# A change to a kernel

A Trainium2 kernel in raw Bass. Each change is traced through the code before it is run; then its result is given, and at the end why.

## The inputs

From the reference program:

~~~python
D_MODEL = 1024
BATCH = 1
SEQ = 512
DEPTH = 2
N_MIXERS = 3
N_A = len(range(0, DEPTH, N_MIXERS))
N_B = len(range(1, DEPTH, N_MIXERS))
N_C = len(range(2, DEPTH, N_MIXERS))
N_SUBLAYERS = 3
N_MOD = 3
CONV_WIDTH = 31
N_HEADS = 16
HEAD_DIM = D_MODEL // N_HEADS
Q_BLOCK = 128
POOL_WINDOWS = (2, 4, 8, 16)
POOL_GROUPS = len(POOL_WINDOWS)
POOL_GROUP_DIM = D_MODEL // POOL_GROUPS
D_FF = ((8 * D_MODEL // 3 + 127) // 128) * 128
EPS = 1e-6
kernel_name = "hybrid_conv_stickbreak_pool_macaron"
_drawn_inputs = setup_inputs
def setup_inputs(seed: int = 0) -> dict:
    key = jax.random.key(seed)
    ks = jax.random.split(key, 26)
    n = lambda k, shape, s: jax.random.normal(k, shape, jnp.float32) * s
    D, F, G = D_MODEL, D_FF, POOL_GROUP_DIM
    return {
        "x": n(ks[0], (BATCH, SEQ, D), 1.0),
        "c": n(ks[1], (BATCH, D), 1.0),
        "cond_w": n(ks[2], (D, D), D ** -0.5),
        "cond_b": n(ks[3], (D,), 0.02),
        "ada_w": n(ks[4], (DEPTH, D, N_SUBLAYERS * N_MOD * D), 0.1 * D ** -0.5),
        "ada_b": n(ks[5], (DEPTH, N_SUBLAYERS * N_MOD * D), 0.02),
        "norm_g": 1.0 + n(ks[6], (DEPTH, N_SUBLAYERS, D), 0.02),
        "ffn_w1": n(ks[7], (DEPTH, 2, D, F), D ** -0.5),
        "ffn_w3": n(ks[8], (DEPTH, 2, D, F), D ** -0.5),
        "ffn_w2": n(ks[9], (DEPTH, 2, F, D), F ** -0.5),
        "a_w_in": n(ks[10], (N_A, D, 2 * D), D ** -0.5),
        "a_b_in": n(ks[11], (N_A, 2 * D), 0.02),
        "a_dw": n(ks[12], (N_A, CONV_WIDTH, D), CONV_WIDTH ** -0.5),
        "a_dw_b": n(ks[13], (N_A, D), 0.02),
        "a_ln_g": 1.0 + n(ks[14], (N_A, D), 0.02),
        "a_ln_b": n(ks[15], (N_A, D), 0.02),
        "a_w_out": n(ks[16], (N_A, D, D), D ** -0.5),
        "a_b_out": n(ks[17], (N_A, D), 0.02),
        "b_w_qkv": n(ks[18], (N_B, D, 3 * D), D ** -0.5),
        "b_q_g": 1.0 + n(ks[19], (N_B, HEAD_DIM), 0.02),
        "b_k_g": 1.0 + n(ks[20], (N_B, HEAD_DIM), 0.02),
        "b_w_o": n(ks[21], (N_B, D, D), D ** -0.5),
        "p_w": n(ks[22], (N_C, POOL_GROUPS, G, G), G ** -0.5),
        "p_b": n(ks[23], (N_C, POOL_GROUPS, G), 0.02),
        "p_scale": 1.0 + n(ks[24], (N_C, D), 0.1),
    }
def setup_inputs(seed=0):
    import zlib
    import numpy as np
    out = dict(_drawn_inputs(seed))
    spreads = {}
    factors = {'cond_b': 8.0,
     'a_b_in': 4.394,
     'a_ln_g': 4.194,
     'a_ln_b': 4.71,
     'a_b_out': 2.816,
     'b_q_g': 8.0,
     'b_k_g': 22.63}
    for name, (base, spread) in spreads.items():
        noise = np.random.default_rng([zlib.crc32(name.encode()), seed]).standard_normal(out[name].shape)
        drawn = base * np.exp(spread * noise) if base else spread * noise
        out[name] = __import__('jax').numpy.asarray(drawn.astype(out[name].dtype))
    for name, factor in factors.items():
        out[name] = (out[name] * factor).astype(out[name].dtype)
    return out
~~~

## The kernel

This version passes the check below. Parts that the changes do not touch are left out, as marked.

~~~python
from contextlib import ExitStack
import numpy as np
import concourse.bass as bass
from concourse import mybir
F32 = mybir.dt.float32
F32R = mybir.dt.float32r
U32 = mybir.dt.uint32
ALU = mybir.AluOpType
ACT = mybir.ActivationFunctionType
P = 128
S = 512
D = 1024
F = 2816
KD = D // P
# ... lines 15 to 17 left out
PB = [5] * KD
TV = [W - 4 * b for b in PB]
# ... lines 20 to 29 left out
SLAB = KD * 2 * P
DOWN = HF * P
GW = 512
# ... lines 33 to 35 left out
N_UP = [0, 50, 88, 142]
N_DOWN = [n + KF for n in N_UP]
N_CONV = N_DOWN[0] + 2 * KD
N_OUT = N_CONV + KD
N_QKV = N_DOWN[2] + 2 * KD
N_WO = N_QKV + 12
assert N_UP[1] == N_OUT + 4 and N_UP[2] == N_DOWN[1] + 2 * KD and N_UP[3] == N_WO + 4
VEC = {}
_at = 0
for _name, _n in (("norm_g", 6 * KD), ("ada_b", 2 * 9 * KD), ("cond_b", KD), ("c", KD), ("b_in", 2 * KD),
                  ("dw_b", KD), ("ln_g", KD), ("ln_b", KD), ("b_out", KD), ("qk_g", 2)):
# ... lines 47 to 61 stand in the diff
        def sb(name, shape, dt=F32):
            return ctx.enter_context(nc.sbuf_tensor(name, shape, dt))
        def sem(name):
            return ctx.enter_context(nc.semaphore(name))
        x = sb("x", [P, KD, S])
        with nc.sbuf_tensor("stk0", [P, 6, S], F32R) as stk0:
            pass
        act_tmp = sb("act_tmp", [P, 2, S])
        with nc.sbuf_tensor("sq_tmp", [P, 2, S], F32) as sq_tmp:
            pass
        parts = sb("parts", [P, 2, S], F32R)
        ss = sb("ss", [P, S])
        ada_acc = sb("ada_acc", [P, GW])
        fac_hi, fac_lo = parts[:, 0, :], parts[:, 1, :]
        ident = sb("ident", [P, P])
        ones = sb("ones", [P, P])
# ... lines 78 to 81 left out
        e_pre = sb("e_pre", [P, KD])
        e_col = sb("e_col", [P, KD])
# ... lines 84 to 91 left out
        w0 = sb("w0", [P, 2, SLAB], F32R)
        raw = [raw0, None]
        wsp = [w0, None]
        with ExitStack() as scope:
            def ov(name, shape, dt=F32):
                return scope.enter_context(nc.sbuf_tensor(name, shape, dt))
            raw[1] = ov("raw1", [P, SLAB])
            wsp[1] = ov("w1", [P, 2, SLAB], F32R)
            ada_raw = ov("ada_raw", [P, 4, GW])
            g_hi = ov("g_hi", [P, KF, S], F32R)
            g_lo = ov("g_lo", [P, KF, S], F32R)
        with ExitStack() as scope:
            ov("pad_h", [P, 4 * SLAB + 2 * KF * S])
            h_hi = ov("h_hi", [P, KD, S], F32R)
# ... lines 106 to 112 stand in the diff
            u = ov("u", [P, 2, S + W - 1])
            v_odd = ov("v_odd", [P, S])
# ... lines 115 to 150 left out
        ps = ctx.enter_context(nc.psum_tensor("ps", [P, 8, S], F32))
        pair = [[ps[:, 0, :], ps[:, 1, :]], [ps[:, 2, :], ps[:, 3, :]]]
        down_ps = [ps[:, 4, :], ps[:, 5, :]]
        row = ps[:, 6, :]
        ada_ps = ps[:, 7, 0:8]
        ada_rows = ps[:, 7, 0:P].rearrange("p (n r) -> p n r", n=4)
        ada_t = ps[:, 7, P:2 * P]
        mean_row = ps[:, 7, :]
        pivot_row = ps[:, 6, :]
        ln_sq, ln_sum = ps[:, 4, 0:4], ps[:, 0, 0:4]
        pivot_ps = ps[:, 7, 0:4]
        pivot_col, off_sq = st[:, 24:28], st[:, 28:32]
# ... lines 163 to 169 stand in the diff
        con_s = sem("con_in")
        out_s = sem("out_written")
        ones_done = sem("ones_done")
        hi_done = sem("hi_done")
        lo_done = sem("lo_done")
# ... lines 175 to 181 stand in the diff
        e_done = sem("e_done")
        sq_done = sem("sq_done")
        ss_step = sem("ss_step")
# ... lines 185 to 194 left out
        gs_done = sem("gs_done")
# ... lines 196 to 206 left out
        bias_done = sem("bias_done")
        fac_kept = sem("fac_kept")
        u0_done = sem("u0_done")
        h_done = sem("h_done")
        h_odd_done = sem("h_odd_done")
# ... lines 212 to 260 left out
        def vcol(name, i, n=1):
            return vec[:, VEC[name] + i:VEC[name] + i + n]
        def mod(layer, sub, which, i=0, n=KD):
            at = ((layer * 3 + sub) * 3 + which) * KD + i
            return mods[:, at:at + n]
# ... lines 266 to 272 left out
        def restack(queue, c, groups):
# ... lines 274 to 277 left out
            for g in groups:
                for j in range(4):
                    at = TV[c] + PB[c] * j
                    queue.dma_start(u_blk[32 * j:32 * j + 32, c % 2, g, 0:n],
                                    u[32 * g:32 * g + 32, c % 2, at:at + n]).then_inc(ublk_s[c % 2], 16)
# ... lines 283 to 287 left out
            return 6 * m
        def entry(m):
# ... lines 290 to 295 stand in the diff
            return (sq_tmp if c % 4 >= 2 else act_tmp)[:, c % 2, :]
        @block.sync
        def _(sp):
            def load(n, src, cols=SLAB):
                if n >= 2:
                    sp.wait_ge(lo_done, n - 1)
                sp.dma_start(raw[n % 2][:, 0:cols], src).then_inc(raw_s[n % 2], 16)
# ... lines 303 to 311 left out
            def ffn_loads(j):
                nb = Q_BODIES[j]
# ... lines 314 to 323 left out
                for lo_i, hi_i in ((1, 7), (7, KD)) if j == 0 else ((1, KD),):
                    with sp.Fori(lo_i, hi_i) as i:
                        for s in range(2):
                            sp.wait_ge(lo_done, N_DOWN[j] + 2 * i - 1 + s)
                            sp.dma_start(raw[s][:, 0:DOWN], down_in[2 * KD * j + 2 * i + s, :, :]) \
                                .then_inc(raw_s[s], 16)
                        if hi_i == 7:
# ... lines 331 to 349 stand in the diff
            sp.wait_ge(x_done, KD)
            sp.dma_start(dw[:, :, :], dw_in).then_inc(dw_s, 16)
            sp.dma_start(dw_blk[:, :], dwb_in).then_inc(dw_s, 16)
            for c in range(KD):
                load(N_CONV + c + 2, mix_in[c + 2, :, :])
                restack(sp, c, (0, 1))
# ... lines 356 to 372 left out
            for c in range(KD):
                at, s_in = stk[c % 2], stk_s[c % 2]
# ... lines 375 to 399 left out
        def _(pool):
            pool.memset(eps_col, EPS).then_inc(ones_done, 1)
            pool.memset(ones[:, :], 1.0).then_inc(ones_done, 1)
            def squares(m, c):
                if c == 0 or c == KD - 1:
                    return
                pool.wait_ge(sq_done, KD * m + c + 1)
                if c > 1:
                    pool.wait_ge(ss_step, ss_steps(m) + c - 1)
                a = sq_tmp[:, 0, :] if c == 1 else ss[:, :]
                pool.tensor_tensor(ss[:, :], a, sq_tmp[:, c % 2, :], ALU.add).then_inc(ss_step, 1)
            def h_odds(m):
                for c in range(1, KD, 2):
# ... lines 413 to 420 stand in the diff
            h_odds(1)
            def v_add(c):
# ... lines 423 to 470 left out
        def _(act):
            def hi(n, cols=SLAB):
                act.wait_ge(raw_s[n % 2], 16 * (n // 2 + 1))
                if n >= 2:
                    act.wait_ge(slab_done, n - 1)
                act.activation(wsp[n % 2][:, 0, 0:cols], raw[n % 2][:, 0:cols], ACT.Copy).then_inc(hi_done, 1)
# ... lines 477 to 484 left out
            def root(m):
# ... lines 486 to 490 left out
                act.activation(st[:, 4:8], row[:, 0:4], ACT.Sqrt, bias=eps_col, scale=1.0 / D) \
                    .then_inc(sqrt_done, 1)
            def entry_high(m, c):
                if c == 0:
                    act.wait_ge(gs_done, (m if m < 2 else m - 1) + 1)
                act.activation(entry(m)[0][:, c, :], x[:, c, :], ACT.Copy, scale=gs[:, c:c + 1]).then_inc(ehi_done, 1)
# ... lines 497 to 503 stand in the diff
                            act.wait_ge(slab_done, FIRST[m] + 1)
                    shift = mod(layer, sub, 0, c, 1)
                    if c % 2:
                        act.activation(t_buf(c), t_buf(c), ACT.Identity, bias=shift).then_inc(hsum_done, 1)
                        act.wait_ge(hsum_done, h_odd_parts(m) + c // 2 + 1)
                        act.activation(h_hi[:, c, :], t_buf(c), ACT.Copy).then_inc(hhi_done, 1)
                    else:
                        act.activation(h_hi[:, c, :], t_buf(c), ACT.Identity, bias=shift).then_inc(hhi_done, 1)
# ... lines 512 to 521 stand in the diff
                    act.activation(tmp, pair[s][0], ACT.Silu).then_inc(silu_done, 1)
                act.wait_ge(g_full, KF * j + 2 * i + s + 1)
                act.activation(g_hi[:, 2 * i + s, :], tmp, ACT.Copy).then_inc(ghi_done, 1)
                if split:
                    act.wait_ge(raw_s[s], 16 * (N_UP[j] // 2 + 2) + 16 * i)
                    act.activation(wsp[s][:, 0, :], raw[s][:, :], ACT.Copy).then_inc(hi_done, 1)
            def ffn(j, m, nxt, last=False):
                nb = Q_BODIES[j]
# ... lines 530 to 539 left out
                for d in range(KD):
# ... lines 541 to 543 left out
                    elif not last:
                        hi(nxt)
                    if not last:
                        square(m, d, x[:, d, :], x_done, KD * max(0, m - 2) + d + 1)
                        entry_high(m, d)
                if not last:
                    hi(nxt + 1)
# ... lines 551 to 562 stand in the diff
            root(1)
            h_his(1, 0, 1)
            def distance(c):
                act.wait_ge(cen_done, c + 1)
# ... lines 567 to 574 stand in the diff
                    act.activation(act_tmp[:, c % 2, :], pair[c % 2][1], ACT.Sigmoid, bias=vcol("b_in", KD + c)) \
                        .then_inc(sig_done, 1)
                if c < KD - 1:
                    hi(N_CONV + c + 2)
# ... lines 579 to 680 left out
        def _(dve):
            def lo(n, cols=SLAB):
# ... lines 683 to 713 stand in the diff
            def factor(m):
                vv, sd, y0, y1 = st[:, 0:4], st[:, 4:8], st[:, 8:12], st[:, 16:20]
                if m == 2:
                    dve.wait_ge(stat_done, m + 1)
                    dve.wait_ge(off_step, 3)
                    dve.scalar_tensor_tensor(out=vv, in0=ln_sq, scalar=1.0 / D, in1=off_sq, op0=ALU.mult,
                                             op1=ALU.subtract).then_inc(vec_step, 1)
                    centre(2)
                    dve.wait_ge(sqrt_done, m + 1)
                else:
                    dve.wait_ge(sqrt_done, m + 1)
                    dve.tensor_scalar(vv, row[:, 0:4], 1.0 / D, EPS, ALU.mult, ALU.add).then_inc(vec_step, 1)
                dve.reciprocal(y0, sd).then_inc(vec_step, 1)
                dve.wait_ge(vec_step, 4 * m + 2)
                dve.tensor_tensor(y1, y0, y0, ALU.mult).then_inc(vec_step, 1)
                dve.wait_ge(vec_step, 4 * m + 3)
                dve.scalar_tensor_tensor(out=y1, in0=y1, scalar=-0.5, in1=vv, op0=ALU.mult, op1=ALU.mult) \
                    .then_inc(vec_step, 1)
                dve.wait_ge(vec_step, 4 * m + 4)
                dve.scalar_tensor_tensor(out=sd, in0=y1, scalar=1.5, in1=y0, op0=ALU.add, op1=ALU.mult) \
                    .then_inc(fac_step, 1)
                dve.wait_ge(fac_step, m + 1)
                dve.tensor_copy(st_r[:, :], sd).then_inc(facr_step, 1)
                for part in range(2):
                    if part == 1:
                        dve.tensor_tensor(y0, sd, f32(st_r[:, :]), ALU.subtract).then_inc(facr_step, 1)
                    dve.wait_ge(facr_step, 2 * m + part + 1)
                    dve.tensor_tensor(
                        (fac_hi, fac_lo)[part].rearrange("p (c m) -> p c m", c=4),
                        ident[:, :].rearrange("p (c m) -> p c m", c=1).broadcast_to((P, 4, P)),
# ... lines 744 to 750 stand in the diff
            def entry_low(m, c):
                dve.wait_ge(ehi_done, KD * ENTRY[m] + c + 1)
                e = entry(m)
                dve.scalar_tensor_tensor(out=e[1][:, c, :], in0=x[:, c, :], scalar=gs[:, c:c + 1],
                                         in1=f32(e[0][:, c, :]), op0=ALU.mult, op1=ALU.subtract).then_inc(elo_done, 1)
            def shift_sums(m):
                n = FIRST[m]
                dve.wait_ge(raw_s[0], 16 * (n // 2 + 1))
                for k in range(KD):
                    src, w = raw[0][:, 2 * k * P:2 * (k + 1) * P], mod(*MODS[m], 0, k, 1)
                    if k == 0:
                        dve.tensor_scalar(shift_acc, src, w, None, ALU.mult).then_inc(shift_step, 1)
                    else:
                        dve.wait_ge(shift_step, KD * ENTRY[m] + k)
                        dve.scalar_tensor_tensor(out=shift_acc, in0=src, scalar=w, in1=shift_acc, op0=ALU.mult,
                                                 op1=ALU.add).then_inc(shift_step, 1)
            def keep_bias(m):
                dve.wait_ge(bias_sum, ENTRY[m] + 1)
                if m == 1:
                    for b in range(2):
                        dve.tensor_tensor(b0[:, b:b + 1], bias_ps[:, b:b + 1], vcol("b_in", KD * b), ALU.add) \
                            .then_inc(bias_done, 1)
                    dve.drain().then_inc(bias_done, 1)
                else:
                    dve.tensor_copy(b0[:, :], bias_ps).then_inc(bias_done, 1)
            def first_factor(m, dst, src):
                if src is pair[0][0] or src is pair[0][1]:
                    dve.wait_ge(slab_done, FIRST[m] + 1)
# ... lines 779 to 793 stand in the diff
                        elif b >= 4:
                            dve.wait_ge(h_done, h_parts(m) + b // 2 - 1)
                        dve.scalar_tensor_tensor(out=t_buf(b), in0=x[:, b, :], scalar=gs[:, b:b + 1],
                                                 in1=row, op0=ALU.mult, op1=ALU.mult).then_inc(t_done, 1)
                    dve.wait_ge(hhi_done, KD * m + c + 1)
# ... lines 799 to 806 stand in the diff
                dve.wait_ge(gate_done, k)
            def x_add(d, src):
                dve.scalar_tensor_tensor(out=x[:, d, :], in0=src, scalar=gt[:, d:d + 1], in1=x[:, d, :],
                                         op0=ALU.mult, op1=ALU.add).then_inc(x_done, 1)
            def up_step(j, i, s, ada, split=True, take=True, first=None):
# ... lines 812 to 818 stand in the diff
                    dve.wait_ge(silu_done, f + 1)
                    dve.wait_ge(u0_done, 2 * ENTRY[first] + 2)
                    dve.scalar_tensor_tensor(out=tmp, in0=up_tmp[1], scalar=b0[:, 1:2], in1=tmp, op0=ALU.add,
                                             op1=ALU.mult).then_inc(g_full, 1)
                else:
                    dve.wait_ge(silu_done, f + 1)
                    dve.tensor_tensor(tmp, tmp, pair[s][1], ALU.mult).then_inc(g_full, 1)
                dve.wait_ge(ghi_done, f + 1)
                dve.tensor_tensor(g_lo[:, 2 * i + s, :], tmp, f32(g_hi[:, 2 * i + s, :]),
                                  ALU.subtract).then_inc(g_done, 1)
                if split:
                    dve.wait_ge(hi_done, n + 3)
                    dve.tensor_tensor(wsp[s][:, 1, :], raw[s][:, :], f32(wsp[s][:, 0, :]), ALU.subtract) \
                        .then_inc(lo_done, 1)
                else:
                    lo(N_DOWN[j] + s, DOWN)
                if ada:
                    q = Q_FFN[j] + i
                    if s == 0 and take:
                        ada_take(q - 1)
                    dve.wait_ge(ada_s, 16 * (2 * q - 11 + s))
# ... lines 840 to 851 stand in the diff
                            up_step(j, i, s, True)
                if nb < 10:
                    with dve.Fori(max(nb, 1), 10) as i:
                        for s in range(2):
                            up_step(j, i, s, False)
# ... lines 857 to 863 left out
                for d in range(KD):
# ... lines 865 to 876 left out
                    if j == 0 and 1 <= d <= 6:
# ... lines 878 to 881 left out
                        ada_half(q, s, ada_raw, ada_acc[:, :])
                if nb == 11:
                    ada_take(Q_FFN[j] + 10 if j else Q_DOWN + 2)
                if m:
                    entry_low(m, KD - 1)
# ... lines 887 to 908 stand in the diff
                b = slice(32 * j, 32 * j + 32)
                dve.tensor_copy(eye_blk[b, :], ident[b, b]).then_inc(eye_done, 1)
# ... lines 911 to 918 left out
            def taps(c, lo_t, hi_t):
                for t in range(lo_t, hi_t):
                    src = u[:, c % 2, t:t + S]
                    w = dw[:, c, t:t + 1]
                    dst = v[:, c, :] if t % 2 == 0 else v_odd[:, :]
# ... lines 924 to 936 left out
            def from_pivot(c):
                dve.wait_ge(pivot_done, 1)
                dve.wait_ge(v_done, c + 1)
                dve.scalar_tensor_tensor(out=prod[:, c, :], in0=pivot_row, scalar=-1.0 / (PIVOT * P), in1=v[:, c, :],
                                         op0=ALU.mult, op1=ALU.add).then_inc(cen_done, 1)
            first_factor(1, prod[:, 0, :], pair[0][1]).then_inc(u0_done, 1)
            first_factor(1, prod[:, 1, :], pair[0][0]).then_inc(u0_done, 1)
            for c in range(KD):
                dve.wait_ge(sig_done, c + 1)
                if c >= 2:
                    dve.wait_ge(ublk_s[c % 2], 256 * (c // 2))
# ... lines 948 to 954 stand in the diff
                dve.wait_ge(u_done, c + 1)
                taps(c, 0, 1)
                if c < KD - 1:
                    lo(N_CONV + c + 2)
# ... lines 959 to 1137 left out
        def _(pe):
# ... lines 1139 to 1142 left out
            def two_chunks(slot, banks, m=None, between=None, at_k=2):
                w = wsp[slot]
                for k in range(KD):
                    if k == at_k and between:
                        between()
                    at = [slice((2 * k + b) * P, (2 * k + b + 1) * P) for b in range(2)]
# ... lines 1149 to 1162 left out
                    for b in range(2):
                        last = pe.matmul(banks[b], w[:, 0, at[b]], h_lo[:, k, :], start=False, stop=(k == KD - 1),
                                         skip_group_check=True)
                return last
            def first_slab(m):
                hi_, lo_ = entry(m)
                w = wsp[0]
                if m in (3, 6):
                    pe.wait_ge(x_done, KD * (m - 2) + KD - 2)
# ... lines 1172 to 1180 stand in the diff
                        at = slice((2 * k + b) * P, (2 * k + b + 1) * P)
                        last = triple(pair[0][b], w[:, 0, at], w[:, 1, at], hi_[:, k, :], lo_[:, k, :],
                                      k == 0, k == KD - 1)
                    if k < KD - 1:
                        last.then_inc(e_used, 1)
                return last
            def bias_sums(m):
                pe.wait_ge(shift_step, KD * (ENTRY[m] + 1))
                if m in (1, 4):
                    pe.wait_ge(mod_done, (Q_DOWN + 2 if m == 1 else Q_FFN[1] + 10) + 1)
                for b in range(2):
                    last = pe.matmul(bias_ps[:, b:b + 1], shift_acc[:, b * P:(b + 1) * P], ones[:, 0:1], start=True,
                                     stop=True, skip_group_check=True)
                last.then_inc(bias_sum, 1)
            def two_chunks_in_turn(slot, banks):
                w = wsp[slot]
                for b in range(2):
                    for k in range(KD):
                        at = slice((2 * k + b) * P, (2 * k + b + 1) * P)
# ... lines 1200 to 1205 left out
            def sums(m):
                def add(src, first, sem_):
                    for c in range(4):
                        last = pe.matmul(row[:, c:c + 1], src[:, c * P:(c + 1) * P], ones[:, 0:1],
                                         start=(first and c == 0), stop=not first, skip_group_check=True)
                    if sem_ is not None:
                        last.then_inc(sem_, 1)
                pe.wait_ge(ss_step, ss_steps(m) + 6)
                add(ss, True, None)
                pe.wait_ge(sq_done, KD * m + KD)
                add(sq_tmp[:, 1, :], False, stat_done)
            def spread(m):
                pe.wait_ge(rdiag_done, 2 * m + 1)
                pe.matmul(row, ones_r[:, :], fac_hi, start=True, stop=False)
                pe.wait_ge(rdiag_done, 2 * m + 2)
                pe.matmul(row, ones_r[:, :], fac_lo, start=False, stop=True).then_inc(row_done, 1)
            def ada_reduce(q):
                pe.wait_ge(ada_step, 8 * q + (STEP0 - 40))
                for b in range(4):
                    last = pe.matmul(ada_rows[32 * b:32 * b + 32, :, :], ones[:, 0:32],
# ... lines 1226 to 1250 stand in the diff
                reduce_ = (lambda: ada_reduce(Q_FFN[j] + i - 1)) if ada and s == 1 else None
# ... lines 1252 to 1263 stand in the diff
                            up_step(j, i, s, None, True)
                if nb < 11:
                    with pe.Fori(nb + 1, 11) as i:
                        for s in range(2):
                            up_step(j, i, s, None, False)
                with pe.Fori(0, KD // 2) as i:
                    for s in range(2):
                        for half in range(2):
# ... lines 1272 to 1274 left out
                            for k in range(HF):
                                at = slice(k * P, (k + 1) * P)
# ... lines 1277 to 1279 left out
                            last.then_inc(slab_done, 1)
                    if j == 0:
                        ada_reduce(Q_DOWN - 1 + i)
                if j and nb == 11:
# ... lines 1284 to 1294 stand in the diff
                if c >= 2:
                    pe.wait_ge(u_done, c - 1)
                if c == 0:
                    first_slab(1).then_inc(slab_done, 1)
                    return
                two_chunks(c % 2, pair[c % 2], 1 if c == 1 else None, pivot if c == PIVOT + 1 else None, 4) \
                    .then_inc(slab_done, 1)
# ... lines 1302 to 1310 left out
            def conv_taps(c):
# ... lines 1312 to 1315 left out
                for t in range(PB[c]):
                    for g in range(4):
                        at = (g * PB[c] + t) * 32
                        last = pe.matmul(ps[32 * g:32 * g + 32, 4 + c % 2, :], taps_w[:, c % 2, at:at + 32],
                                         u_blk[:, c % 2, g, t:t + S], start=(t == 0), stop=(t == PB[c] - 1),
                                         skip_group_check=True)
# ... lines 1322 to 1363 left out
            for s in range(12):
# ... lines 1365 to 1370 left out
                else:
# ... lines 1372 to 1374 left out
                    for c in range(4):
                        dst = pair[s % 2][c // 2][:, 256 * (c % 2):256 * (c % 2) + 256]
                        for k in range(KD):
                            at = slice(2 * P * k, 2 * P * (k + 1))
# ... lines 1379 to 1390 left out
            def logits(t, p):
# ... lines 1392 to 1394 left out
                at = stk[c2 % 2]
# ... lines 1396 to 1406 left out
                for c in blocks:
                    keys = slice(P * c, P * (c + 1))
                    seen = slice(P * c, S)
                    for part in range(2):
                        last = pe.matmul(zps[:, span(base, c, P * c)], at[:, half, keys],
                                         at[:, 2 + 2 * half + part, seen], start=False, stop=False,
                                         skip_group_check=True)
# ... lines 1414 to 1518 left out
~~~

## The check

Each version is built for the chip and then run in the instruction-level simulator with its race detector on. The run must end, and the outputs must be finite and agree with the reference within bounds. A version can fail by a data race, a semaphore race, a deadlock, NaN or inf, wrong values, a read of memory that it has not written, or a refusal by the build. The simulator fills memory that was never written with NaN and refuses most reads of bytes that still belong to an earlier tile.

## Change 1, to the kernel above

~~~diff
--- before.py
+++ after.py
@@ -47,15 +47,17 @@
     VEC[_name] = _at
     _at += _n
 NVEC = _at
-START_ROWS = [6, 6, 6, 7, 7, 7]
-STEP0 = sum(START_ROWS)
+START = [0, 1, 4, 5, 2, 3]
+START_AT = [(0, 1), (2, 3), (4, 5), (6, 7), (8, 9), (0, 1)]
+START_USE = [1, 1, 1, 1, 1, 2]
+STEP0 = 1
 Q_FFN = [6, 20, 31]
 Q_BODIES = [11, 11, 7, 0]
 Q_DOWN = 17
-ENTRY = {1: 0, 3: 1, 4: 2, 5: 3, 6: 4}
-FIRST = {1: N_CONV, 3: N_UP[1], 4: N_UP[2], 5: N_QKV, 6: N_UP[3]}
-FFN_ENTRY = [None, 3, 4, 6]
-MODS = {1: (0, 1), 3: (0, 2), 4: (1, 0), 5: (1, 1), 6: (1, 2)}
+ENTRY = {0: 0, 1: 1, 3: 2, 4: 3, 5: 4, 6: 5}
+FIRST = {0: N_UP[0], 1: N_CONV, 3: N_UP[1], 4: N_UP[2], 5: N_QKV, 6: N_UP[3]}
+FFN_ENTRY = [0, 3, 4, 6]
+MODS = {0: (0, 0), 1: (0, 1), 3: (0, 2), 4: (1, 0), 5: (1, 1), 6: (1, 2)}
 def trunk(nc, x_in, up_in, down_in, mix_in, ada_in, vec_in, dw_in, dwb_in, con_in, ind_in, sel_in, out):
     ctx = ExitStack()
     with ctx:
@@ -106,7 +108,7 @@
             h_lo = ov("h_lo", [P, KD, S], F32R)
         with ExitStack() as scope:
             ov("pad_a", [P, 4 * SLAB])
-            stage = [ov(f"stage{i}", [P, 4, GW]) for i in range(6)]
+            stage = [ov(f"stage{i}", [P, 4, GW]) for i in range(10)]
         with ExitStack() as scope:
             ov("pad_b", [P, 4 * SLAB])
             v = ov("v", [P, KD, S])
@@ -163,7 +165,7 @@
         zps = ps[:, :, :].rearrange("p b s -> p (b s)")
         x_in_s = [sem(f"x_in{i}") for i in range(2)]
         vec_s = sem("vec_in")
-        stage_s = [sem(f"stage_in{i}") for i in range(6)]
+        stage_s = [sem(f"stage_in{i}") for i in range(10)]
         raw_s = [sem("raw0_in"), sem("raw1_in")]
         ada_s = sem("ada_in")
         dw_s = sem("dw_in")
@@ -175,7 +177,6 @@
         slab_done = sem("slab_done")
         half_done = sem("half_done")
         ada_step = sem("ada_step")
-        start_pe = sem("start_pe")
         ada_col = sem("ada_col")
         ada_sum = sem("ada_sum")
         mod_done = sem("mod_done")
@@ -290,6 +291,11 @@
             return (e_hi, e_lo) if m in (3, 6) else (h_hi, h_lo)
         shift_acc = act_tmp[:, 1, 0:2 * P]
         bias_ps = ps[:, 7, 16:18]
+        c_wide, e_wide = (ada_acc[:, 32 * KD * i:32 * KD * (i + 1)].rearrange("p (k r) -> p k r", r=32) for i in range(2))
+        def wide(ap):
+            return ap.rearrange("p (k r) -> p k r", r=1).broadcast_to((P, KD, 32))
+        def bias_steps(m):
+            return ENTRY[m] + 1 + (2 if m else 0)
         def qk_square(c):
             return (sq_tmp if c % 4 >= 2 else sq_qk)[:, c % 2, :]
         def t_buf(c):
@@ -331,19 +337,22 @@
                             load_ada(2 * Q_DOWN - 1 + i)
             sp.dma_start(vec[:, :], vec_in).then_inc(vec_s, 16)
             sp.dma_start(ident[:, :], con_in[:, 0, :]).then_inc(vec_s, 16)
-            for a in range(12):
-                g = a // 2 - 3
-                if a >= 6:
-                    sp.wait_ge(ada_step, sum(START_ROWS[:g]) + (START_ROWS[g] if a % 2 else 4))
-                if a >= 6 and a % 2:
-                    sp.wait_ge(start_pe, g + 1)
-                sp.dma_start(stage[a % 6][:, :, :].rearrange("p k n -> p (k n)"), ada_in[a, :, :]) \
-                    .then_inc(stage_s[a % 6], 16)
-                if a == 5:
-                    for i in range(2):
-                        sp.dma_start(x[:, 4 * i:4 * i + 4, :], x_in[:, 4 * i:4 * i + 4, :]).then_inc(x_in_s[i], 16)
-            for s in range(2):
-                load(N_UP[0] + s, up_in[s, :, :])
+            def load_group(n):
+                for s in range(2):
+                    b, a = START_AT[n][s], 2 * START[n] + s
+                    if START_USE[n] == 2:
+                        sp.wait_ge(ada_sum, 1)
+                    sp.dma_start(stage[b][:, :, :].rearrange("p k n -> p (k n)"), ada_in[a, :, :]).then_inc(stage_s[b], 16)
+            load_group(0)
+            load_group(1)
+            for i in range(2):
+                sp.dma_start(x[:, 4 * i:4 * i + 4, :], x_in[:, 4 * i:4 * i + 4, :]).then_inc(x_in_s[i], 16)
+            load(N_UP[0], up_in[0, :, :])
+            load_group(2)
+            load_group(3)
+            load(N_UP[0] + 1, up_in[1, :, :])
+            load_group(4)
+            load_group(5)
             ffn_loads(0)
             for c in range(2):
                 load(N_CONV + c, mix_in[c, :, :])
@@ -413,8 +422,6 @@
                     pool.wait_ge(hhi_done, KD * m + c + 1)
                     pool.tensor_tensor(h_lo[:, c, :], t_buf(c), f32(h_hi[:, c, :]), ALU.subtract) \
                         .then_inc(h_odd_done, 1)
-            for c in range(KD):
-                squares(0, c)
             h_odds(0)
             for c in range(KD):
                 squares(1, c)
@@ -497,7 +504,7 @@
             def h_his(m, layer, sub):
                 for c in range(KD):
                     act.wait_ge(t_done, KD * m + c + 1)
-                    if m and entry(m)[0] is h_hi:
+                    if entry(m)[0] is h_hi:
                         if c < KD - 1:
                             act.wait_ge(e_used, (KD - 1) * ENTRY[m] + c + 1)
                         else:
@@ -512,10 +519,10 @@
             def up_step(j, i, s, split=True, first=None):
                 n = N_UP[j] + 2 * i + s
                 tmp = act_tmp[:, s, :]
-                if first:
+                if first is not None:
                     tmp = up_tmp[0]
                     act.wait_ge(u0_done, 2 * ENTRY[first] + 1)
-                    act.wait_ge(bias_done, ENTRY[first] + 1)
+                    act.wait_ge(bias_done, bias_steps(first))
                     act.activation(tmp, tmp, ACT.Silu, bias=b0[:, 0:1]).then_inc(silu_done, 1)
                 else:
                     act.wait_ge(slab_done, n + 1)
@@ -551,12 +558,15 @@
             act.wait_ge(ones_done, 2)
             act.activation(st[:, 21:22], ones[:, 0:1], ACT.Silu)
             act.wait_ge(mod_done, 2)
+            act.activation(e_wide, wide(e_pre[:, :]), ACT.Silu).then_inc(e_done, 1)
             act.activation(e_col[:, :], e_pre[:, :], ACT.Silu).then_inc(e_done, 1)
             for c in range(KD):
                 square(0, c, x[:, c, :], x_in_s[c // 4], 16)
+            hi(N_UP[0])
             table()
+            for c in range(KD):
+                entry_high(0, c)
             root(0)
-            hi(N_UP[0])
             hi(N_UP[0] + 1)
             h_his(0, 0, 0)
             ffn(0, 1, N_CONV)
@@ -567,8 +577,8 @@
                 act.activation(prod[:, c, :], prod[:, c, :], ACT.Square).then_inc(sq_done, 1)
             for c in range(KD):
                 if c == 0:
-                    act.wait_ge(u0_done, 1)
-                    act.wait_ge(bias_done, 3)
+                    act.wait_ge(u0_done, 2 * ENTRY[1] + 1)
+                    act.wait_ge(bias_done, bias_steps(1))
                     act.activation(prod[:, 0, :], prod[:, 0, :], ACT.Sigmoid, bias=b0[:, 1:2]).then_inc(sig_done, 1)
                 else:
                     act.wait_ge(slab_done, N_CONV + c + 1)
@@ -683,31 +693,29 @@
                 dve.wait_ge(hi_done, n + 1)
                 dve.tensor_tensor(wsp[n % 2][:, 1, 0:cols], raw[n % 2][:, 0:cols], f32(wsp[n % 2][:, 0, 0:cols]), ALU.subtract) \
                     .then_inc(lo_done, 1)
-            def ada_half(q, s, buf, acc, rows=4):
-                for k in range(rows):
-                    a = (sum(START_ROWS[:q]) if isinstance(q, int) and q < 6 else 8 * q + (STEP0 - 48)) + 4 * s + k
-                    col = 4 * s + k
-                    w = e_col[:, col:col + 1] if not isinstance(q, int) or q >= 2 else vcol("c", col)
+            def ada_half(q, s, buf, acc):
+                for k in range(4):
+                    a = 8 * q + (STEP0 - 48) + 4 * s + k
+                    w = e_col[:, 4 * s + k:4 * s + k + 1]
                     if s == 0 and k == 0:
                         dve.tensor_scalar(acc, buf[:, k, :], w, None, ALU.mult).then_inc(ada_step, 1)
                     else:
                         dve.wait_ge(ada_step, a)
                         dve.scalar_tensor_tensor(out=acc, in0=buf[:, k, :], scalar=w, in1=acc, op0=ALU.mult,
                                                  op1=ALU.add).then_inc(ada_step, 1)
-            def ada_take(q):
-                dve.wait_ge(ada_sum, q + 1)
+            def ada_take(q, n=None):
+                n = q if n is None else n
+                dve.wait_ge(ada_sum, n + 1)
                 if isinstance(q, int) and q < 2:
                     dst, b = e_pre[:, 4 * q:4 * q + 4], vcol("cond_b", 4 * q, 4)
                 else:
                     dst = mods[:, :].rearrange("p (g n) -> p g n", n=4)[:, q - 2, :]
                     b = vcol("ada_b", 0, 144).rearrange("p (g n) -> p g n", n=4)[:, q - 2, :]
-                if not isinstance(q, int) or q >= 6:
-                    dve.transpose(ada_t, ps[:, 7, 0:P]).then_inc(ada_col, 1)
-                    dve.wait_ge(ada_col, q - 5)
-                    dve.tensor_tensor(dst, ada_t.rearrange("p (n r) -> p n r", n=4)[:, :, 0], b, ALU.add) \
-                        .then_inc(mod_done, 1)
-                    return
-                dve.tensor_tensor(dst, ada_ps.rearrange("p (n b) -> p n b", b=2)[:, :, 0], b, ALU.add).then_inc(mod_done, 1)
+                dve.transpose(ada_t, ps[:, 7, 0:P]).then_inc(ada_col, 1)
+                dve.wait_ge(ada_col, n + 1)
+                dve.tensor_tensor(dst, ada_t.rearrange("p (n r) -> p n r", n=4)[:, :, 0], b, ALU.add).then_inc(mod_done, 1)
+            def start_take(n):
+                ada_take(START[n], n)
             def centre(c):
                 dve.scalar_tensor_tensor(out=v[:, c, :], in0=mean_row, scalar=-1.0 / D, in1=v[:, c, :], op0=ALU.mult,
                                          op1=ALU.add).then_inc(vc_done, 1)
@@ -744,7 +752,7 @@
                         (f32(st_r[:, :]), y0)[part].rearrange("p (c m) -> p c m", m=1).broadcast_to((P, 4, P)),
                         ALU.mult).then_inc(rdiag_done, 1)
             def gains(m, layer, sub):
-                dve.wait_ge(mod_done, 2 + 18 * layer + 6 * sub + 4)
+                dve.wait_ge(mod_done, 2 + 18 * layer + 6 * sub + 4 if m else 4)
                 dve.scalar_tensor_tensor(out=gs[:, :], in0=mod(layer, sub, 1), scalar=1.0,
                                          in1=vcol("norm_g", (3 * layer + sub) * KD, KD), op0=ALU.add,
                                          op1=ALU.mult).then_inc(gs_done, 1)
@@ -779,15 +787,20 @@
                 dve.wait_ge(fac_kept, ENTRY[m] + 1)
                 return dve.tensor_tensor(dst, src, ss[:, :], ALU.mult)
             def h_lows(m, layer, sub):
+                factor(m)
+                if m == 0:
+                    start_take(4)
+                lo(FIRST[m] + 1)
                 if m:
-                    factor(m)
-                    lo(FIRST[m] + 1)
                     keep_bias(m)
-                else:
-                    gains(m, layer, sub)
                 dve.wait_ge(gs_done, (m if m < 2 else m - 1) + 1)
                 dve.wait_ge(row_done, m + 1)
                 for c in range(0, KD, 2):
+                    if m == 0 and c == 0:
+                        dve.wait_ge(mod_done, 5)
+                    if m == 0 and c == 4:
+                        start_take(5)
+                        dve.wait_ge(mod_done, 6)
                     for b in (c, c + 1):
                         if b >= 4 and b % 2:
                             dve.wait_ge(h_odd_done, h_odd_parts(m) + b // 2 - 1)
@@ -799,8 +812,11 @@
                     dve.scalar_tensor_tensor(out=h_lo[:, c, :], in0=t_buf(c), scalar=mod(layer, sub, 0, c, 1),
                                              in1=f32(h_hi[:, c, :]), op0=ALU.add, op1=ALU.subtract) \
                         .then_inc(h_done, 1)
-                if m:
-                    dve.tensor_copy(ss[:, :], row).then_inc(fac_kept, 1)
+                dve.tensor_copy(ss[:, :], row).then_inc(fac_kept, 1)
+                if m == 0:
+                    dve.wait_ge(h_odd_done, 3)
+                    shift_sums(0)
+                    keep_bias(0)
             def gate(layer, sub, k, factor_):
                 dve.wait_ge(mod_done, 2 + 18 * layer + 6 * sub + 6)
                 dve.tensor_scalar(gt[:, :], mod(layer, sub, 2), 1.0, factor_, ALU.add, ALU.mult).then_inc(gate_done, 1)
@@ -812,7 +828,7 @@
                 n = N_UP[j] + 2 * i + s
                 f = KF * j + 2 * i + s
                 tmp = act_tmp[:, s, :]
-                if first:
+                if first is not None:
                     tmp = up_tmp[0]
                     first_factor(first, up_tmp[0], pair[0][0]).then_inc(u0_done, 1)
                     first_factor(first, up_tmp[1], pair[0][1]).then_inc(u0_done, 1)
@@ -840,12 +856,8 @@
                     ada_half(q, s, ada_raw, ada_acc[:, :])
             def ffn(j, k, layer, sub, nxt, last=False, m=None):
                 nb = Q_BODIES[j]
-                if nb:
-                    for s in range(2):
-                        up_step(j, 0, s, True, take=False, first=FFN_ENTRY[j] if s == 0 else None)
-                elif FFN_ENTRY[j]:
-                    for s in range(2):
-                        up_step(j, 0, s, False, first=FFN_ENTRY[j] if s == 0 else None)
+                for s in range(2):
+                    up_step(j, 0, s, bool(nb), take=False, first=FFN_ENTRY[j] if s == 0 else None)
                 if nb:
                     with dve.Fori(1, min(nb, 10)) as i:
                         for s in range(2):
@@ -887,22 +899,24 @@
             dve.wait_ge(ones_done, 2)
             dve.tensor_copy(ones_r[:, :], ones[:, :]).then_inc(ones_done, 1)
             dve.wait_ge(vec_s, 32)
-            for q in range(6):
-                if q == 2:
-                    ada_take(1)
-                    dve.wait_ge(e_done, 1)
-                dve.wait_ge(stage_s[2 * q % 6], 16 * (q // 3 + 1))
-                ada_half(q, 0, stage[2 * q % 6], act_tmp[:, q % 2, :])
-                if q == 5:
-                    factor(0)
-                if q >= 1 and q != 2:
-                    ada_take(q - 1)
-                dve.wait_ge(stage_s[(2 * q + 1) % 6], 16 * (q // 3 + 1))
-                ada_half(q, 1, stage[(2 * q + 1) % 6], act_tmp[:, q % 2, :], rows=START_ROWS[q] - 4)
+            dve.tensor_copy(c_wide, wide(vcol("c", 0, KD))).then_inc(ada_step, 1)
+            start_take(0)
+            start_take(1)
+            dve.wait_ge(e_done, 2)
+            for c in range(1, KD - 1):
+                dve.wait_ge(sq_done, c + 1)
+                if c > 1:
+                    dve.wait_ge(ss_step, c - 1)
+                a = sq_tmp[:, 0, :] if c == 1 else ss[:, :]
+                dve.tensor_tensor(ss[:, :], a, sq_tmp[:, c % 2, :], ALU.add).then_inc(ss_step, 1)
             lo(N_UP[0])
-            ada_take(5)
+            start_take(2)
+            start_take(3)
+            gains(0, 0, 0)
+            dve.wait_ge(gs_done, 1)
+            for c in range(KD):
+                entry_low(0, c)
             h_lows(0, 0, 0)
-            lo(N_UP[0] + 1)
             ffn(0, 1, 0, 0, N_CONV, m=1)
             h_lows(1, 0, 1)
             for j in range(4):
@@ -948,7 +962,7 @@
                     dve.wait_ge(tap_one, c - 1)
                 value, bias, gate_ = pair[c % 2][0], vcol("b_in", c), act_tmp[:, c % 2, :]
                 if c == 0:
-                    dve.wait_ge(u0_done, 2)
+                    dve.wait_ge(u0_done, 2 * ENTRY[1] + 2)
                     value, bias, gate_ = prod[:, 1, :], b0[:, 0:1], prod[:, 0, :]
                 dve.scalar_tensor_tensor(out=u[:, c % 2, W - 1:], in0=value, scalar=bias, in1=gate_, op0=ALU.add,
                                          op1=ALU.mult).then_inc(u_done, 1)
@@ -1172,9 +1186,12 @@
                 for k in range(KD):
                     if k == 2:
                         sums(m)
+                    if k == 4 and m == 0:
+                        start_group(4)
                     if k == 5:
                         spread(m)
-                        bias_sums(m)
+                        if m:
+                            bias_sums(m)
                     pe.wait_ge(ehi_done, KD * ENTRY[m] + k + 1)
                     pe.wait_ge(elo_done, KD * ENTRY[m] + k + 1)
                     for b in range(2):
@@ -1226,25 +1243,22 @@
                                      ada_acc[:, :].rearrange("p (n b r) -> p n b r", n=4, b=4)[:, :, b, :],
                                      start=True, stop=True, skip_group_check=True)
                 last.then_inc(ada_sum, 1)
-            def start_group(q, between=None):
-                if q == 2:
+            def start_group(n):
+                if n == 0:
+                    pe.wait_ge(ada_step, 1)
+                if n == 2:
                     pe.wait_ge(e_done, 1)
-                pe.wait_ge(stage_s[(2 * q + 1) % 6], 16 * (q // 3 + 1))
-                if q >= 1:
-                    pe.wait_ge(mod_done, q)
-                w = stage[(2 * q + 1) % 6]
-                for c in range(4):
-                    for k in range(START_ROWS[q] - 4, 4):
-                        b = e_col[:, 4 + k:5 + k] if q >= 2 else vcol("c", 4 + k)
-                        last = pe.matmul(ada_ps[:, 2 * c:2 * c + 1], w[:, k, c * P:(c + 1) * P], b,
-                                         start=(c == 0 and k == START_ROWS[q] - 4), stop=False, skip_group_check=True)
-                last.then_inc(start_pe, 1)
-                if between:
-                    between()
-                pe.wait_ge(ada_step, sum(START_ROWS[:q + 1]))
-                for c in range(4):
-                    last = pe.matmul(ada_ps[:, 2 * c:2 * c + 1], act_tmp[:, q % 2, c * P:(c + 1) * P], ones[:, 0:1],
-                                     start=False, stop=True, skip_group_check=True)
+                if n >= 1:
+                    pe.wait_ge(ada_col, n)
+                for s in range(2):
+                    at = START_AT[n][s]
+                    pe.wait_ge(stage_s[at], 16 * START_USE[n])
+                    w = stage[at][:, :, :].rearrange("p k (n b r) -> p k n b r", n=4, b=4)
+                    for k in range(4):
+                        for b in range(4):
+                            last = pe.matmul(ada_rows[32 * b:32 * b + 32, :, :],
+                                             (c_wide if n < 2 else e_wide)[:, 4 * s + k, :], w[:, k, :, b, :],
+                                             start=(s == 0 and k == 0), stop=(s == 1 and k == 3), skip_group_check=True)
                 last.then_inc(ada_sum, 1)
             def up_step(j, i, s, m, ada):
                 pe.wait_ge(lo_done, N_UP[j] + 2 * i + s + 1)
@@ -1252,12 +1266,13 @@
                 two_chunks(s, pair[s], m, reduce_).then_inc(slab_done, 1)
             def ffn(j, m):
                 nb = Q_BODIES[j]
-                if m:
-                    pe.wait_ge(lo_done, N_UP[j] + 1)
-                    first_slab(m).then_inc(slab_done, 1)
-                else:
-                    up_step(j, 0, 0, m, False)
-                up_step(j, 0, 1, m if m else None, False)
+                pe.wait_ge(lo_done, N_UP[j] + 1)
+                first_slab(m).then_inc(slab_done, 1)
+                if m == 0:
+                    start_group(5)
+                up_step(j, 0, 1, m, False)
+                if m == 0:
+                    bias_sums(0)
                 if nb:
                     with pe.Fori(1, min(nb + 1, 11)) as i:
                         for s in range(2):
@@ -1284,11 +1299,11 @@
                     ada_reduce(Q_FFN[j] + 10)
             pe.wait_ge(ones_done, 3)
             pe.wait_ge(vec_s, 32)
-            for q in range(4):
-                start_group(q)
-            sums(0)
-            start_group(4)
-            start_group(5, lambda: spread(0))
+            for n in range(4):
+                start_group(n)
+            pe.wait_ge(lo_done, 1)
+            for _ in range(8):
+                pe.matmul(down_ps[1], w0[:, 0, 0:P], w0[:, 0, 0:S], start=True, stop=True, skip_group_check=True)
             ffn(0, 0)
             def conv_in(c):
                 pe.wait_ge(lo_done, N_CONV + c + 1)
~~~

### Trace

1. Hunks in order.
   - Constants: `START`, `START_AT`, `START_USE` are new, `STEP0` becomes 1, and entry 0 joins `ENTRY`, `FIRST`, `FFN_ENTRY`, `MODS`.
   - `stage` and `stage_s` grow from 6 to 10; `start_pe` goes.
   - New: `c_wide`, `e_wide` in `ada_acc`, and `bias_steps`.
   - SP: start loads regrouped; slab 0 is loaded before groups 2 and 3, slab 1 before groups 4 and 5.
   - Pool: `squares(0, c)` removed. ACT: writes `e_wide`, does `hi(0)` early, adds `entry_high(0, c)`.
   - DVE: start rows no longer multiplied; `ada_take` always transposes in bank 7; squares of m=0 summed into `ss`; `entry_low(0, c)`; `shift_sums(0)` and `keep_bias(0)` end `h_lows(0)`.
   - PE: `first_slab(0)`, `start_group` matmuls into `ada_rows` (bank 7), eight matmuls into bank 5, `bias_sums(0)`.

2. Space and overlay of `stage`. `pad_a` is 4*SLAB = 8192 floats. KF follows from N_OUT + 4 = KF + 28 = 50, so KF = 22. Ten stages take 20480 floats; the g region has 2*22*512 = 22528. So `h_hi` and `h_lo`, which begin after `pad_h`, are clear. Does `g_hi[:, 0]` hit stage 0 while group 5 is read there? ACT writes it after `g_full`, which DVE gives after `start_take(5)`, which waits `ada_sum` 6. Stage 0's second load waits `ada_sum` 1. Both close.

3. `c_wide` and `e_wide`: 2 * 32 * 8 = 512 floats, exactly GW. DVE writes `c_wide` with `ada_step` 1 and PE waits `ada_step` 1. ACT writes `e_wide` with `e_done` 1 and PE waits it at n == 2. The next writer of `ada_acc` is `ada_half(6, ...)`, after `start_take(5)`. Its first wait inside is a = 48 - 47 + 1 = 2, and `ada_step` is then 1 + 1 = 2. Closed.

4. Sum of squares on DVE. c = 1..6 gives six increments of `ss_step`; `sums(0)` waits `ss_steps(0) + 6`. Pool's next write to `ss` waits `sq_done` 10, from squares taken after `x_done` in the FFN's down part, later than `first_factor(0)`'s reads. No competing increments are seen.

5. Bank 7 in the start groups. After group 0, DVE runs
   `dve.transpose(ada_t, ps[:, 7, 0:P]).then_inc(ada_col, 1)`,
   `dve.wait_ge(ada_col, n + 1)`,
   `dve.tensor_tensor(dst, ada_t...[:, :, 0], b, ALU.add).then_inc(mod_done, 1)`.
   PE's next group has `if n >= 1: pe.wait_ge(ada_col, n)`, then matmuls into `ada_rows`, which is `ps[:, 7, 0:P]`, on all four quadrants.
   - n = 1: `ada_col` 1 fires when the transpose ends. It releases both PE's group 1 and DVE's `tensor_tensor`, which still reads `ada_t` = `ps[:, 7, P:2*P]`.
   - Does another wait of PE order the two? `stage_s[2]` and `stage_s[3]` come from loads SP issues with no wait. `e_done` at n = 2 needs `mod_done` 2, so group 2 is ordered after the read of take 1. For n = 1, 3, 4 and 5 only `ada_col` and the stage semaphores stand in `start_group`. Group 4 sits behind the entry waits of `first_slab`: `elo_done` comes from DVE after take 3, so it is ordered. Group 1 and group 3 are not. Group 5 follows `ehi_done`/`elo_done` and `spread(0)`, whose `rdiag_done` precedes take 4, so it is not ordered with take 4's read.
   - The bytes differ (columns 0..127 against 128..255) but the bank and quadrants are the same. The Trainium skill's PSUM page says a TensorE write and a VectorE access to one bank and quadrant at once raise `PSUM_COLLISION`, whatever the address. The removed line `pe.wait_ge(mod_done, q)` waited for the old read. This is an unordered bank conflict, first reachable at group 1.

6. Slab 0 in `raw[0]`. `shift_sums(0)` waits `raw_s[0]` 16 and reads `raw[0][:, 2*k*P : 2*(k+1)*P]` for k = 0..7, at the end of `h_lows(0)`. DVE has issued `lo(N_UP[0])` long before, so `lo_done` reaches 1 early. Who writes `raw[0]` next?
   - Slab 2 does. By the rule `sp.wait_ge(lo_done, n - 1)` it needs `lo_done` 1. The up loads of `ffn_loads(0)` are left out, so could some hidden wait hold slab 2 back until `shift_sums(0)`?
   - On `ada_step` of q = 6: impossible. `up_step(0, 0, s=0)` first waits `hi_done` n+3 = 3, which needs slab 2, and only afterwards runs `ada_half(6, 0, ...)`; such a wait would be a deadlock.
   - On `shift_step` in the j = 0 load: the earlier code did no shift sums before the first FFN, so it would have hung.
   - `lo_done` 2 is no protection: `lo(FIRST[m] + 1)` also runs before `shift_sums(0)`. `lo_done` 3 needs slab 2 itself.
   - So none of the natural guards orders the DMA of slab 2 after these reads. The exact hidden wait is unseen, but the DMA is very likely free to overwrite slab 0, giving a second data race and a wrong bias.

7. `shift_acc` = `act_tmp[:, 1, 0:256]` shares bytes with `t_buf(5)`. `dve.wait_ge(h_odd_done, 3)` covers Pool's reads for c = 1, 3, 5, and ACT's reads precede them through `hhi_done`. Closed.

8. `ss` and `b0`. `fac_kept` becomes 1 after the copy of `row`, and `first_factor(0)` waits `ENTRY[0] + 1` = 1. `bias_steps(0)` = 1 and `keep_bias(0)` gives one increment. For m = 1, two adds and a drain bring 4, and `bias_steps(1)` = 1 + 1 + 2 = 4. Closed.

9. Entry path and deadlock. `gains(0)` waits `mod_done` 4: takes 0, 1, then groups 4 and 5, the two halves of the scale. `entry_high(0, c)` waits `gs_done` 1. PE runs k = 0..7 with `sums(0)` at 2, `start_group(4)` at 4 (needs `ada_col` 4, given) and `spread(0)` at 5, fed by ACT's `root(0)` and DVE's `factor(0)`. `h_his(0)` waits `e_used` c + 1, then the slab. `keep_bias(0)` waits `bias_sum` 1, which PE gives after the second up slab; that slab needs `lo_done` 2 and the h parts, both earlier on DVE. No cycle appears.

10. The eight matmuls into `down_ps[1]` read `w0` after `lo_done` 1, which follows `hi_done` 1, so part 0 is written. Bank 5 has no other user at that time. Closed.

11. Ranking. The bank 7 conflict of step 5 is met first: one increment of `ada_col` releases a PE write and a DVE read of the same bank, and nothing printed orders them. The overwrite of `raw[0]` in step 6 is later and is also a race. No build refusal or deadlock stands in front of them. The forecast is a data race.

Verdict before the run: it fails with a data race (chance of passing: 7 in 100).

### Result

The version failed with a data race.

~~~text
PsumBankConflict: PSUM bank conflict (core 0): PE WRITE(ps) and the earlier DVE READ(ps) both use PSUM bank 7, partitions 0-31, and nothing orders them: the earlier instruction is DVE instruction #4 and engine PE is only synchronized with DVE instructions through #3.
Prior Instruction I-2406 : DVE TensorTensor wait:S[ada_col]>=1 out=[dt.float32@e_pre_set:[[8, 128], [1, 4]]] in=[dt.float32@ps_set+3712:[[4096, 128], [32, 4]], dt.float32@vec_set+192:[[258, 128], [1, 4]]] op=AluOpType.add  update:S[mod_done]++1
Current Instruction I-4713 :  PE Matmult wait:S[stage_in2]>=16 out=[dt.float32@ps_set+3584:[[4096, 32], [1, 128]]] in=[dt.float32@stage2_set:[[2048, 128], [128, 4], [1, 32]], dt.float32@ada_acc_set:[[512, 128], [1, 32]]] start_tensor_calc=True stop_tensor_calc=False tile_size=(128, 32) tile_position=(0, 0) 
~~~

## Trying a fix

Step 5: I-2406 is take 0's add, the bank 7 read that gives `mod_done` 1; I-4713 is group 1's matmul, and `ada_col` 1 orders PE only through transpose #3. PE needs `mod_done` n for every group. Step 6's likely overwrite of `raw[0]` gets a `shift_step` wait.

~~~diff
--- before.py
+++ after.py
@@ -354,4 +354,5 @@
             load_group(4)
             load_group(5)
+            sp.wait_ge(shift_step, KD)
             ffn_loads(0)
             for c in range(2):
@@ -1250,5 +1251,5 @@
                     pe.wait_ge(e_done, 1)
                 if n >= 1:
-                    pe.wait_ge(ada_col, n)
+                    pe.wait_ge(mod_done, n)
                 for s in range(2):
                     at = START_AT[n][s]
~~~

Take n - 1 raises `mod_done` to n with its last bank 7 read, so groups 1 to 5 all follow it. The sums behind `shift_step` 8 need slab 0, slab 1's split and the six groups, all loaded before the new SP wait, so no cycle is expected. Slab 2 then follows the reads of `raw[0]`. The remaining risk is a left-out line, such as the place of `up_tmp` or waits inside `two_chunks`. Chance of passing: 70 in 100.

The patched version passed the check.

No chip ran the patched version. The second hunk, `pe.wait_ge(mod_done, n)`, cures the bank fault. "PE needs `mod_done` n for every group" is too wide: group 0 has no earlier read, and step 5 shows groups 2 and 4 already ordered. The first hunk, `sp.wait_ge(shift_step, KD)`, rests on left-out lines of `ffn_loads` and was not run alone. It holds every load of `ffn_loads(0)` until the shift sums have ended, and whether the left-out lines already held slab 2 back is not printed.

## Why change 1 failed

The deciding rule goes by bank and quadrant, not by address; the Trainium skill's PSUM page states it. Before the change `pe.wait_ge(mod_done, q)` held each start group of PE behind the bank 7 read of the take before it. A chip would be harmed too if the accesses overlap: besides the error that step 5 names, the page reports status 1004 and mostly wrong data for the colliding read.

The trace in hindsight. Step 5 decided it, naming the pair before the run. One reason in step 9 is false: it places all the h parts of the second up slab on DVE, but the odd parts of `h_lo` come from Pool's `h_odds`, and `h_hi` comes from ACT. Neither waits for `keep_bias(0)`, so the finding of no cycle stands. The failing run settles only group 1; the same gap at groups 3 and 5 was not reached there, and the patched version closes both. Step 6's second race rests on the left-out lines of `ffn_loads`, and no run showed it. Its reason against a hidden `shift_step` wait does not hold for a wait made only where `FFN_ENTRY[j]` is not None: for j = 0 the earlier code would have skipped it instead of hanging, and the change sets that entry to 0. In the patched version SP waits for all eight increments of `shift_step` before `ffn_loads(0)`, so slab 2 follows the reads of `raw[0]` whatever those lines hold.

To carry over. When a change replaces the semaphore that hands a PSUM bank back to PE, list every DVE and ACT read and write of that bank in the quadrants that PE writes next, and check that PE's waits cover the last one on each engine, even where the columns are disjoint.
